# A change to a kernel

A Trainium2 kernel in Tile. Each change is traced through the code before it is run; then its result is given, and at the end why.

## The reference

~~~python
import numpy as np
def setup_inputs():
    num_nodes, num_edges, dim = 4096, 65536, 128
    src = np.random.randint(0, num_nodes, size=num_edges)
    dst = np.random.randint(0, num_nodes, size=num_edges)
    return {
        "node_features": np.random.randn(num_nodes, dim).astype(np.float32),
        "edge_index_src": src.astype(np.int32),
        "edge_index_dst": dst.astype(np.int32),
    }
def reference(node_features: np.ndarray, edge_index_src: np.ndarray,
              edge_index_dst: np.ndarray) -> np.ndarray:
    num_nodes, dim = node_features.shape
    output = np.zeros((num_nodes, dim), dtype=np.float32)
    for i in range(len(edge_index_src)):
        output[edge_index_dst[i]] += node_features[edge_index_src[i]]
    return output
import numpy as _np_drawn
_drawn = setup_inputs
def setup_inputs():
    _np_drawn.random.seed(219964988)
    return _drawn()
~~~

## The kernel

This version passes the check below.

~~~python
from contextlib import ExitStack
import concourse.bass as bass
import concourse.tile as tile
from concourse import bass_utils, mybir
from concourse._compat import with_exitstack
from concourse.masks import make_identity, make_lower_triangular
P = 128
F32 = mybir.dt.float32
F32R = mybir.dt.float32r
BF16 = mybir.dt.bfloat16
I32 = mybir.dt.int32
U16 = mybir.dt.uint16
OP = mybir.AluOpType
AX = mybir.AxisListType
NB = 32
NCH = 24
NJ = 22
NH = NCH // 2
NQ = NCH // 4
QH = NQ // 2
CODE0 = 0x2000
BIG = 4096.0
GROUPS = (4,) * 8
WARM = 38
LATER = (1, 3)
WHOLE = (1, 2)
STEPS = {1: (1, 1), 3: (2,), 4: (2,), 5: (2,)}
for _g in range(3, 8):
    for _s in (4 * _g - 10, 4 * _g - 9, 4 * _g - 8, 4 * _g - 4, 4 * _g - 3):
        STEPS[_s] = STEPS.get(_s, ()) + (_g,)
WIN = ((0, 7, 0, 64), (7, 14, 4, 100), (14, NJ, 20, P))
@with_exitstack
def kernel_body(
    ctx: ExitStack,
    tc: tile.TileContext,
    node_features: bass.AP,
    edge_index_src: bass.AP,
    edge_index_dst: bass.AP,
    out: bass.AP,
):
    nc = tc.nc
    N, D = node_features.shape
    E = edge_index_src.shape[0]
    T = E // P
    src32 = edge_index_src.tensor.reshape([E]).bitcast(I32)
    dst32 = edge_index_dst.tensor.reshape([E]).bitcast(I32)
    cst = ctx.enter_context(tc.tile_pool(name="cst", bufs=1))
    flagp = ctx.enter_context(tc.tile_pool(name="flagp", bufs=1))
    fmax = flagp.tile([P, 16], F32, name="fmax")
    flag_i = flagp.tile([1, 1], I32, name="flag_i")
    ident = cst.tile([P, P], F32, name="ident")
    make_identity(nc, ident[:])
    with ExitStack() as fast:
        fast.enter_context(tc.manual_schedule())
        _fast(fast, tc, node_features, src32, dst32, out, ident, fmax, flag_i, T)
    over = nc.values_load(flag_i[0:1, 0:1], min_val=0, max_val=1)
    with tc.If(over > 0):
        _general(tc, node_features, edge_index_src, edge_index_dst, out, ident)
def _fast(ctx, tc, X, src32, dst32, out, ident, fmax, flag_i, T):
    nc = tc.nc
    V, S, G, PE = nc.vector, nc.scalar, nc.gpsimd, nc.tensor
    COPY = mybir.ActivationFunctionType.Copy
    RELU = mybir.ActivationFunctionType.Relu
    sb1 = ctx.enter_context(tc.tile_pool(name="sb1", bufs=1))
    sb2 = ctx.enter_context(tc.tile_pool(name="sb2", bufs=2))
    ps = ctx.enter_context(tc.tile_pool(name="ps", bufs=2, space=bass.MemoryType.PSUM))
    NT = NCH * NJ
    raw = sb1.tile([P, 5 * NT], I32, name="raw", tag="c1")
    rawd = raw[:, :2 * NT].rearrange("p (t w) -> p t w", w=2)
    raws = raw[:, 2 * NT:4 * NT].rearrange("p (t w) -> p t w", w=2)
    code_i = raw[:, 4 * NT:].bitcast(U16)[:, :NT]
    sblk_i = raw[:, 4 * NT:].bitcast(U16)[:, NT:]
    QN = [(T // 4 + NQ - 1 - q) // NQ for q in range(NQ)]
    runs = [(0, 1), (1, 2), (2, NQ)]
    assert QN[0] <= NJ and sum(QN) * 4 == T
    assert all(QN[q] == QN[a] for a, b in runs for q in range(a, b))
    for a, b in runs:
        at, n = 8 * sum(QN[:a]), 4 * QN[a]
        for queue, of, to in ((nc.sync, dst32, rawd), (nc.scalar, src32, raws)):
            queue.dma_start(
                out=to.rearrange("p (q n) w -> p q n w", q=NQ)[:, a:b, :n],
                in_=bass.AP(of, at, [[2 * T, P], [2 * n, b - a], [2, n], [1, 2]]))
    for t, v in ((rawd, 4096), (raws, 0)):
        for a, b in runs:
            if QN[a] < NJ:
                V.memset(t.rearrange("p (q n) w -> p q n w", q=NQ)[:, a:b, 4 * QN[a]:], v)
    NX = 4
    BX = NB // NX
    xft = sb1.tile([P, NX, BX, P], F32, name="xf", tag="F")
    xf = [xft[:, i] for i in range(NX)]
    def load_x():
        V.memset(xft[:, :, 0, :1], 0.0)
        for i in range(NX):
            nc.sync.dma_start(out=xf[i], in_=X[i * BX * P:(i + 1) * BX * P, :].rearrange(
                "(s p) f -> p s f", p=P))
    identb = sb1.tile([P, P], BF16, name="identb")
    before = sb1.tile([P, P], BF16, name="before")
    ones = sb1.tile([P, P], BF16, name="ones")
    early2 = sb1.tile([P, 2 * P], BF16, name="early2")
    early = early2[:, :P]
    lists = sb1.tile([P, 4], BF16, name="lists")
    dests = sb1.tile([P, 4], BF16, name="dests")
    minus = sb1.tile([P, 1], F32, name="minus")
    one = sb1.tile([P, 1], F32, name="one")
    iota = sb1.tile([P, P], U16, name="iota")
    iotas = sb1.tile([P, P], U16, name="iotas")
    G.memset(ones[:], 1.0)
    p1 = [sb1.tile([P, 2, NJ, P], BF16, name=f"p1{i}", tag=f"t2{i}") for i in range(2)]
    for t in p1:
        for j0, j1, m0, m1 in WIN:
            if m0 > 0:
                V.memset(t[:, :, j0:j1, :m0], 0.0)
            if m1 < P:
                V.memset(t[:, :, j0:j1, m1:], 0.0)
    V.tensor_copy(out=identb[:], in_=ident[:])
    def keep_busy(n):
        psw = ps.tile([P, 512], F32, name="psw", tag="psA", bufs=4)
        for i in range(n):
            PE.matmul(out=psw[:, :P], lhsT=ones[:], rhs=ones[:], start=True, stop=True)
    keep_busy(WARM)
    loaded = sb1.tile([P, 1], F32, name="loaded")
    S.activation(out=loaded[:], in_=ones[:, :1], func=RELU)
    G.affine_select(out=before[:], in_=ones[:], pattern=[[1, P]], base=0,
                    channel_multiplier=-1, compare_op=OP.is_gt, fill=0.0)
    G.affine_select(out=early[:], in_=before[:], pattern=[[1, P]], base=0,
                    channel_multiplier=-1, compare_op=OP.not_equal, fill=BIG)
    G.memset(early2[:, P:], 1.0)
    G.memset(minus[:], -BIG)
    G.memset(one[:], 1.0)
    G.iota(iota[:], pattern=[[1, P]], base=0, channel_multiplier=0)
    G.iota(iotas[:], pattern=[[1, P]], base=CODE0 >> 7, channel_multiplier=0)
    iota4 = sb1.tile([P, NB, 4], U16, name="iota4")
    G.iota(iota4[:], pattern=[[1, NB], [0, 4]], base=1, channel_multiplier=0)
    iotax = sb1.tile([P, NB // 2, 2], U16, name="iotax")
    G.iota(iotax[:], pattern=[[2, NB // 2], [-1, 2]], base=1, channel_multiplier=0)
    psi = ps.tile([P, 4, P // 2], I32, name="psi", tag="psi", bufs=1)
    V.tensor_copy(out=psi[:, 0], in_=iota[:].bitcast(I32))
    def selectors():
        with nc.allow_low_precision(reason="zeros and ones"):
            for t, by in ((lists, "p (k b) -> p k b"), (dests, "p (b k) -> p k b")):
                V.tensor_reduce(out=t[:], in_=identb[:].rearrange(by, k=4), op=OP.add, axis=AX.X)
    def more_iotas(which):
        for i, t in which:
            V.tensor_copy(out=psi[:, i, :t.shape[1] // 2], in_=t.bitcast(I32))
    piota, piotas = psi[:, 0].bitcast(U16), psi[:, 1].bitcast(U16)
    pswap = psi[:, 3].bitcast(U16)
    p2a = sb1.tile([P, 2, NCH, P], BF16, name="p2a")
    NL = NJ * 4
    d_lo = raw[:, :2 * NT].bitcast(U16).rearrange("p (t w) -> p t w", w=4)[:, :, 0]
    s_lo = raw[:, 2 * NT:4 * NT].bitcast(U16).rearrange("p (t w) -> p t w", w=4)[:, :, 0]
    kd = sb1.tile([P, NQ, NL, 2], U16, name="kd", tag="K0")
    kab = sb1.tile([P, NQ, NL], F32, name="kab", tag="K1")
    def by_quad(t):
        return t.rearrange("p (q j l) -> p q j l", q=NQ, l=4)
    def dst_keys(q):
        V.tensor_single_scalar(
            out=kd[:, q].rearrange("p (j l) k -> p j l k", l=4),
            in_=by_quad(d_lo)[:, q, :, :, None].to_broadcast([P, NJ, 4, 2]),
            scalar=7, op=OP.logical_shift_right)
    def codes():
        V.tensor_scalar(out=code_i, in0=s_lo, scalar1=127, scalar2=7,
                        op0=OP.bitwise_and, op1=OP.logical_shift_left)
        V.scalar_tensor_tensor(out=code_i, in0=d_lo, scalar=127, in1=code_i,
                               op0=OP.bitwise_and, op1=OP.bitwise_or)
        V.tensor_single_scalar(out=sblk_i, in_=s_lo, scalar=7, op=OP.logical_shift_right)
    def words(a, b):
        ts = slice(a * NL, b * NL)
        to = kab[:].rearrange("p q n -> p (q n)")
        for dt, k, v, bias in ((U16, 1, code_i, CODE0), (BF16, 0, sblk_i, 1)):
            S.activation(out=to.bitcast(dt).rearrange("p (n k) -> p n k", k=2)[:, ts, k],
                         in_=v[:, ts], func=COPY, bias=float(bias))
    xr = [sb1.tile([P, NB // 2, 2, P], F32R, name=f"xr{h}") for h in range(2)]
    def x_part(i, v, hs=(0, 1)):
        blks = slice(i % 2 * BX, (i % 2 + 1) * BX)
        if v == 0:
            S.copy(out=xr[i // 2][:, blks, 0, :], in_=xf[i])
        else:
            for h in hs:
                bs = slice(i % 2 * BX + h * BX // 2, i % 2 * BX + (h + 1) * BX // 2)
                G.tensor_tensor(out=xr[i // 2][:, bs, 1, :], op=OP.subtract,
                                in0=xf[i][:, h * BX // 2:(h + 1) * BX // 2],
                                in1=xr[i // 2][:, bs, 0, :])
    oh1, sums, rank1, v1 = {}, {}, {}, {}
    def onehot(dst, keys2, n, m=P, io=None, m0=0):
        io = (piota if io is None else io)[:, None, m0:m0 + m].to_broadcast([P, n, m])
        V.tensor_tensor(
            out=dst.rearrange("p i (m k) -> p i m k", k=2),
            in0=io.rearrange("p i (m k) -> p i m k", k=2),
            in1=keys2[:, :, None, :].to_broadcast([P, n, m // 2, 2]), op=OP.is_equal)
    def oh1q(q):
        return oh1[q // 2][:, q % 2]
    def buckets1(q):
        if q % 2 == 0:
            oh1[q // 2] = sb1.tile([P, 2, NL, NB], BF16, name="oh1", tag=f"o{q // 2}")
        onehot(oh1q(q), kd[:, q], NL, NB, io=pswap if q % 2 else piota)
    def column_sums1(q):
        pst = ps.tile([P, 512], F32, name="pst", tag=("ps2", "pso")[q % 2], bufs=1)
        for j in range(NJ):
            PE.matmul(out=pst[:, j:j + 1],
                      lhsT=oh1q(q)[:, 4 * j:4 * j + 4, :].rearrange("p l b -> p (l b)"),
                      rhs=ones[:, :1], start=True, stop=True)
        sums[q] = pst
    def scan(q):
        pst = sums[q]
        if q == 0:
            sums[q] = sb1.tile([P, NJ], BF16, name="sums1")
        else:
            sums[q] = sb2.tile([P, NJ], F32, name="sums")
        V.tensor_tensor_scan(out=sums[q][:], data0=ones[:, :NJ], data1=pst[:, :NJ],
                             initial=-BIG if q else 0.0, op0=OP.mult, op1=OP.add)
    def before_by_two(oh, cum, biases):
        psc = ps.tile([P, 512], F32, name="psc", tag="psA", bufs=4)
        for i in range(len(biases)):
            at = 2 * i * P
            PE.matmul(out=psc[:, at:at + 2 * P], lhsT=oh[:, 2 * i], rhs=early2[:],
                      start=True, stop=False)
            PE.matmul(out=psc[:, at + P:at + 2 * P], lhsT=oh[:, 2 * i + 1], rhs=early2[:, :P],
                      start=False, stop=True)
        for i, bias in enumerate(biases):
            S.activation(out=cum[:, 2 * i:2 * i + 2].rearrange("p j e -> p (j e)"),
                         in_=psc[:, 2 * i * P:2 * (i + 1) * P], func=RELU, bias=bias)
    def counts_by_two(q):
        cum = sb1.tile([P, NJ, P], BF16, name="cum", tag=f"c{q % 2}")
        col = oh1q(q).rearrange("p (j l) b -> p j (l b)", l=4)
        for j0 in range(0, NJ, 4):
            js = range(j0, min(j0 + 4, NJ))
            before_by_two(col[:, j0:js.stop], cum[:, j0:js.stop],
                          [sums[q][:, j - 1:j] if j else minus[:] for j in js[::2]])
            yield
        psr = ps.tile([P, 512], F32, name="psr", tag="psA", bufs=4)
        for j in range(NJ):
            PE.matmul(out=psr[:, 4 * j:4 * j + 4], lhsT=cum[:, j], rhs=lists[:],
                      start=True, stop=True)
        take_ranks(q, psr)
    def take_ranks(q, psr):
        rank1[q] = sb2.tile([P, 4, NJ, 2], BF16, name="rank1", bufs=3)
        for k in range(2):
            S.copy(out=rank1[q][:, :, :, k], in_=psr[:, :NL].rearrange("p (j l) -> p l j", l=4))
    def counts(q):
        cum = sb1.tile([P, NB, NL], BF16, name="cum", tag=f"c{q % 2}")
        for j0 in range(0, NJ, 4):
            n = min(4, NJ - j0)
            psc = ps.tile([P, 512], F32, name="psc", tag="psA", bufs=4)
            PE.matmul(out=psc[:, :n * P], lhsT=early[:],
                      rhs=oh1q(q)[:, 4 * j0:4 * (j0 + n), :].rearrange("p t b -> p (t b)"),
                      start=True, stop=j0 + n == 1)
            for j in range(max(j0, 1), j0 + n):
                PE.matmul(out=psc[:, (j - j0) * P:(j - j0 + 1) * P],
                          lhsT=sums[q][:, j - 1:j].to_broadcast([P, P]), rhs=identb[:],
                          start=False, stop=j == j0 + n - 1)
            S.activation(out=cum[:, :, 4 * j0:4 * (j0 + n)], func=RELU, bias=minus[:],
                         in_=psc[:, :n * P].rearrange("p (t b) -> p b t", b=NB))
            yield
        psr = ps.tile([P, 512], F32, name="psr", tag="psA", bufs=4)
        for b in range(NB):
            PE.matmul(out=psr[:, :NL], lhsT=identb[:], rhs=cum[:, b, :],
                      start=b == 0, stop=b == NB - 1)
        take_ranks(q, psr)
    def count(q, n=99):
        for _ in range(n):
            next(counting[q], None)
    counting = [counts_by_two(q) if q else counts(q) for q in range(NQ)]
    def spread1(q):
        v1[q] = sb1.tile([P, NL, NB], F32, name="v1", tag=f"A{q % 2}")
        for l in range(4):
            G.tensor_tensor(out=v1[q][:, l::4], in0=oh1q(q)[:, l::4], op=OP.mult,
                            in1=kab[:, q, l::4, None].to_broadcast([P, NJ, NB]))
    def place(q):
        at = (q % 2 * QH + q // 2) * 4
        return slice(at, at + 4)
    sa = sb1.tile([P, NCH, NB], BF16, name="sa")
    sbk = sb1.tile([P, NCH, NB], BF16, name="sbk")
    def move1(q, meanwhile):
        tag, bufs = ("psA", 4) if q == NQ - 2 else ("misc", 1)
        psm = ps.tile([P, 512], F32, name="psm", tag=tag, bufs=bufs)
        for l in range(4):
            t = p1[l // 2]
            n = QN[q]
            for j0, j1, m0, m1 in WIN:
                j1 = min(j1, n)
                onehot(t[:, l % 2, j0:j1, m0:m1], rank1[q][:, l, j0:j1], j1 - j0, m1 - m0, m0=m0)
            meanwhile(l)
            for j in range(n):
                PE.matmul(out=psm[:, l * 64:(l + 1) * 64], lhsT=t[:, l % 2, j, :],
                          rhs=v1[q][:, 4 * j + l].bitcast(BF16),
                          start=j == 0, stop=j == n - 1)
        pv = psm[:, :256].rearrange("p (l b k) -> p l b k", l=4, k=2)
        S.copy(out=sbk[:, place(q), :], in_=pv[:, :, :, 0])
        S.copy(out=sa[:, place(q), :], in_=pv[:, :, :, 1])
    done = []
    def evacuate(k, pso):
        res = sb2.tile([P, 512], F32, name="res")
        S.copy(out=res[:], in_=pso[:])
        done.append((k, res))
    def finish():
        for k, res in done:
            psx = ps.tile([P, 512], F32, name="psx", tag="misc", bufs=1)
            for i in range(4):
                PE.transpose(psx[:, i * P:(i + 1) * P], res[:, i * P:(i + 1) * P], ident[:])
            rows = sb2.tile([P, 4, P], F32, name="rows", bufs=1)
            S.copy(out=rows[:].rearrange("p i f -> p (i f)"), in_=psx[:])
            nc.sync.dma_start(
                out=out[4 * k * P:4 * (k + 1) * P, :].rearrange("(i p) f -> p i f", p=P),
                in_=rows[:])
        done.clear()
    def leave(k, pso):
        res = sb2.tile([P, 512], F32, name="res")
        rows = sb2.tile([P, 4, P], F32, name="rows", bufs=1)
        parts = [(0, S.copy, nc.sync, "misc"), (1, V.tensor_copy, nc.scalar, "ps2")]
        for h, copy, _, _ in parts:
            copy(out=res[:, h * 256:(h + 1) * 256], in_=pso[:, h * 256:(h + 1) * 256])
        for h, copy, queue, tag in parts:
            psx = ps.tile([P, 512], F32, name="psx", tag=tag, bufs=1)
            for i in range(2):
                at = (2 * h + i) * P
                PE.transpose(psx[:, i * P:(i + 1) * P], res[:, at:at + P], ident[:])
            copy(out=rows[:, 2 * h:2 * h + 2].rearrange("p i f -> p (i f)"), in_=psx[:, :256])
            queue.dma_start(
                out=out[(4 * k + 2 * h) * P:(4 * k + 2 * h + 2) * P, :].rearrange(
                    "(i p) f -> p i f", p=P), in_=rows[:, 2 * h:2 * h + 2])
    dst_keys(0)
    buckets1(0)
    load_x()
    column_sums1(0)
    keep_busy(6)
    more_iotas([(1, iotas[:]), (2, iota4[:].rearrange("p s k -> p (s k)"))])
    scan(0)
    selectors()
    more_iotas([(3, iotax[:].rearrange("p s k -> p (s k)"))])
    for q in range(1, NQ):
        dst_keys(q)
    codes()
    buckets1(1)
    count(0, 4)
    words(0, 1)
    spread1(0)
    count(0, 2)
    words(1, NQ)
    keep_busy(16)
    column_sums1(1)
    spread1(1)
    buckets1(2)
    count(0)
    scan(1)
    column_sums1(2)
    buckets1(3)
    count(1, 6)
    scan(2)
    column_sums1(3)
    keys2 = {}
    p2b = [p2a[:, 0], p2a[:, 1]]
    rank2 = sb1.tile([P, len(GROUPS), 2, NCH, 2, 2], BF16, name="rank2")
    T0 = {}
    def start0():
        T0["o"] = sb1.tile([P, NCH, NB, 4], BF16, name="oh0", tag="oh0")
        both = sb1.tile([P, 2, NCH, NB, 4], BF16, name="vc0", tag="o0")
        T0["v"], T0["c"] = both[:, 0], both[:, 1]
        T0["s"] = sb1.tile([P, NCH], F32, name="sums0")
        T0["r"] = rank2[:, 0]
        T0["p"] = ps.tile([P, 512], F32, name="pst0", tag="pso", bufs=1)
        T0["x"] = ps.tile([P, 512], F32, name="ps0", tag="ps2", bufs=1)
    def keys0(q):
        cs = place(q)
        V.tensor_tensor(
            out=T0["o"][:, cs], op=OP.is_equal,
            in0=psi[:, 2].bitcast(U16).rearrange("p (s k) -> p s k", k=4)[
                :, None].to_broadcast([P, 4, NB, 4]),
            in1=sbk[:, cs, None, :4].to_broadcast([P, 4, NB, 4]))
    def payloads0(q):
        cs = place(q)
        G.tensor_tensor(
            out=T0["v"][:, cs], in0=T0["o"][:, cs], op=OP.mult,
            in1=sa[:, cs, None, :4].to_broadcast([P, 4, NB, 4]))
    def sums0(q):
        cs = place(q)
        for c in range(cs.start, cs.stop):
            PE.matmul(out=T0["p"][:, c:c + 1], rhs=ones[:, :1], start=True, stop=True,
                      lhsT=T0["o"][:, c].rearrange("p s k -> p (s k)"))
    def scan0(q):
        cs = slice(place(q).start // NH * NH, place(q).stop)
        V.tensor_tensor_scan(out=T0["s"][:, cs], data0=ones[:, :cs.stop - cs.start], initial=-BIG,
                             data1=T0["p"][:, cs], op0=OP.mult, op1=OP.add)
    def counts0(q):
        cs = place(q)
        before_by_two(T0["o"][:, cs].rearrange("p c s k -> p c (s k)"),
                      T0["c"][:, cs].rearrange("p c s k -> p c (s k)"),
                      [T0["s"][:, c - 1:c] if c % NH else minus[:]
                       for c in range(cs.start, cs.stop, 2)])
    def ranks0(cs, psr, halves=1):
        n = cs.stop - cs.start
        psr = psr[:, :halves * 4 * n]
        to = T0["r"].rearrange("p j (h c) u k -> p h c j u k", h=2)
        h0 = cs.start // NH
        at = slice(cs.start % NH, cs.start % NH + n)
        for h in range(halves):
            for c in range(n):
                PE.matmul(out=psr[:, 4 * (n * h + c):4 * (n * h + c) + 4], rhs=dests[:],
                          lhsT=T0["c"][:, (h0 + h) * NH + at.start + c].rearrange("p s k -> p (s k)"),
                          start=True, stop=True)
        for h in range(halves):
            for k in range(2):
                S.copy(out=to[:, h0 + h, at, :, :, k],
                       in_=psr[:, 4 * n * h:4 * n * (h + 1)].rearrange(
                           "p (c j u) -> p c j u", j=2, u=2))
    def ranks0_apart(cs):
        ranks0(cs, ps.tile([P, 512], F32, name="psr0", tag="psA", bufs=4))
    def pair_onehot(t, r, cs):
        onehot(t[:, cs].rearrange("p c (u m) -> p (c u) m", u=2),
               r[:, cs].rearrange("p c u k -> p (c u) k"), 2 * (cs.stop - cs.start), 64)
    def permute0(j, cs):
        pair_onehot(p2b[j], T0["r"][:, j], cs)
    def permuted0(j, spans):
        for c in [c for span in spans for c in range(span.start, span.stop)]:
            at = (c // NH * 2 + j) * 64
            PE.matmul(out=T0["x"][:, at:at + 64], lhsT=p2b[j][:, c, :],
                      rhs=T0["v"][:, c, :, 2 * j:2 * j + 2], start="x0" not in T0,
                      stop=c == last0.stop - 1, skip_group_check=True)
            T0["x0"] = True
    def take_pairs(pa, x):
        x = x.rearrange("p (a j s u) -> p a j s u", a=2, j=2, u=2)
        d = pa.rearrange("p (s j a) -> p a j s", j=2, a=2)
        S.copy(out=d[:64], in_=x[:64, :, :, :, 0])
        for a in range(2):
            S.copy(out=d[64:, 1 - a], in_=x[64:, a, :, :, 1])
    def put_keys(k, pa):
        ks = [sb2.tile([P, 4 * NB, 2], U16, name=n) for n in ("slo2", "dlo2")]
        pau = pa.bitcast(U16).rearrange("p (n w) -> p n w", w=2)[:, :, 1:].to_broadcast([P, 4 * NB, 2])
        for t, arg, op in zip(ks, (7, 127), (OP.logical_shift_right, OP.bitwise_and)):
            V.tensor_single_scalar(out=t[:], in_=pau, scalar=arg, op=op)
        keys2[k] = ks
    last0 = place(NQ - 1)
    EARLY0 = (slice(0, 8), slice(NH, NH + 8))
    def beside(q, l):
        if (q, l) == (2, 2):
            start0()
            keys0(0)
            keys0(1)
        if (q, l) == (2, 3):
            sums0(0)
            sums0(1)
        if (q, l) == (3, 0):
            scan0(0)
            scan0(1)
            counts0(0)
            counts0(1)
        if (q, l) in ((3, 2), (4, 2), (5, 2)):
            keys0(q - 1)
        if (q, l) in ((3, 3), (4, 3), (5, 3)):
            sums0(q - 1)
        if (q, l) in ((4, 0), (5, 0)):
            scan0(q - 2)
            counts0(q - 2)
        if (q, l) == (5, 0):
            for p in range(4):
                payloads0(p)
        if (q, l) == (5, 1):
            x_part(2, 0)
        if (q, l) == (5, 2):
            ranks0(EARLY0[0], T0["x"][:, 384:], 2)
            x_part(0, 1, (0,))
            payloads0(4)
        if (q, l) == (5, 3):
            x_part(3, 0)
    def during(q):
        def step(l):
            beside(q, l)
            if l == 0:
                if 1 <= q < NQ - 3:
                    column_sums1(q + 3)
                return
            if l == 1 and q + 1 < NQ:
                count(q + 1)
            if l == 1:
                if q + 3 < NQ:
                    scan(q + 3)
            if q + 2 < NQ:
                count(q + 2, 2)
        return step
    for q in range(NQ):
        if q == NQ - 1:
            p2c = sb1.tile([P, 2, NCH, P], BF16, name="p2c", tag="o2")
            p2b += [p2c[:, 0], p2c[:, 1]]
        move1(q, during(q))
        if q + 4 < NQ:
            buckets1(q + 4)
        if q in (3, 4):
            x_part(q - 3, 0)
        if q + 2 < NQ:
            spread1(q + 2)
    first = [sum(GROUPS[:g]) for g in range(len(GROUPS))]
    owed = {}
    def pass2(g):
        d0 = first[g]
        T2 = {}
        def tiles():
            T2["o"] = sb1.tile([P, NCH, NB, 4], BF16, name="oh2", tag=("o1", "c0")[g % 2])
        def flat(k, h=None):
            t = T2[k][:].rearrange("p c s k -> p c (s k)")
            return t if h is None else t.rearrange("p (h c) w -> p h c w", h=2)
        def counted():
            T2["c"] = sb1.tile([P, NCH, NB, 4], BF16, name="cum2", tag=("o0", "oh0")[g % 2])
        def buckets(c0=0, c1=NCH):
            if "o" not in T2:
                tiles()
            V.tensor_tensor(
                out=T2["o"][:, c0:c1], op=OP.is_equal,
                in0=psi[:, 2].bitcast(U16).rearrange("p (s k) -> p s k", k=4)[
                    :, None].to_broadcast([P, c1 - c0, NB, 4]),
                in1=sbk[:, c0:c1, None, d0:d0 + 4].to_broadcast([P, c1 - c0, NB, 4]))
        def payloads():
            T2["v"] = sb1.tile([P, NCH, NB, 4], BF16, name="v2", tag=("F", "c1")[g % 2])
            for c in range(0, NCH, 4):
                G.tensor_tensor(out=T2["v"][:, c:c + 4], in0=T2["o"][:, c:c + 4], op=OP.mult,
                                in1=sa[:, c:c + 4, None, d0:d0 + 4].to_broadcast([P, 4, NB, 4]))
        def two_chunks():
            T2["t"] = sb1.tile([P, NH, P], BF16, name="two2", tag="two2")
            oh = flat("o").rearrange("p (i t) w -> p i t w", t=2)
            for i in range(0, NH, 4):
                G.tensor_tensor(out=T2["t"][:, i:i + 4], in0=oh[:, i:i + 4, 0],
                                in1=oh[:, i:i + 4, 1], op=OP.add)
        def before_all():
            counted()
            psb = ps.tile([P, 512], F32, name="psb", tag="misc", bufs=1)
            of = T2["t"] if "t" in T2 else flat("o")
            n = of.shape[1] // 2
            for c in range(2 * n):
                h = c // n
                PE.matmul(out=psb[:, h * P:(h + 1) * P], lhsT=before[:], rhs=of[:, c],
                          start=c % n == 0, stop=c % n == n - 1)
            S.copy(out=flat("c", 2)[:, :, 0], in_=psb[:, :2 * P].rearrange("p (h w) -> p h w", h=2))
        def running():
            cum, oh = flat("c", 2), flat("o", 2)
            for c in range(1, NH):
                G.tensor_tensor(out=cum[:, :, c], in0=cum[:, :, c - 1], in1=oh[:, :, c - 1], op=OP.add)
        def running_by_two():
            cum = flat("c", 2)
            two = T2["t"][:].rearrange("p (h i) w -> p h i w", h=2)
            for i in range(1, NH // 2):
                G.tensor_tensor(out=cum[:, :, 2 * i], in0=cum[:, :, 2 * i - 2], in1=two[:, :, i - 1],
                                op=OP.add)
            cum, oh = [flat(k).rearrange("p (i t) w -> p i t w", t=2) for k in "co"]
            for i in range(0, NH, 4):
                G.tensor_tensor(out=cum[:, i:i + 4, 1], in0=cum[:, i:i + 4, 0],
                                in1=oh[:, i:i + 4, 0], op=OP.add)
        def masked():
            for c in range(0, NCH, 4):
                G.tensor_tensor(out=flat("c")[:, c:c + 4], in0=flat("c")[:, c:c + 4],
                                in1=flat("o")[:, c:c + 4], op=OP.mult)
        def halves():
            if g in WHOLE:
                return
            V.tensor_tensor(out=T2["c"][:, :, :NB // 2], in0=T2["c"][:, :, :NB // 2],
                            in1=T2["c"][:, :, NB // 2:], op=OP.add)
        def ranks():
            psr = ps.tile([P, 512], F32, name="psr2", tag="ps2", bufs=1)
            n = NB if g in WHOLE else NB // 2
            for b in range(n):
                PE.matmul(out=psr[:, :4 * NCH], lhsT=identb[:], rhs=T2["c"][:, :, b, :],
                          start=b == 0, stop=b == n - 1)
            T2["r"] = rank2[:, g]
            for k in range(2):
                S.copy(out=T2["r"][:, :, :, :, k],
                       in_=psr[:, :4 * NCH].rearrange("p (c j u) -> p j c u", j=2, u=2))
        def permutations(j):
            pair_onehot(p2b[d0 // 2 % 4 + j], T2["r"][:, j], slice(0, NCH))
        def permuted(j):
            if j == 0:
                T2["ps2"] = ps.tile([P, 512], F32, name="ps2", tag="ps2", bufs=1)
            ps2 = T2["ps2"]
            for c in range(NCH):
                at = (c // NH * 2 + j) * 64
                PE.matmul(out=ps2[:, at:at + 64], lhsT=p2b[d0 // 2 % 4 + j][:, c, :],
                          rhs=T2["v"][:, c, :, 2 * j:2 * j + 2],
                          start=c % NH == 0, stop=c % NH == NH - 1)
            if j == 1:
                take_pairs(ps2[:, 8 * NB:8 * NB + P], ps2[:, :8 * NB])
        def quad_keys():
            put_keys(g, T2["ps2"][:, 8 * NB:8 * NB + P])
        def column_sums():
            T2["p"] = ps.tile([P, 512], F32, name="pst2", tag="misc", bufs=1)
            for c in range(NCH):
                PE.matmul(out=T2["p"][:, c:c + 1], lhsT=flat("o")[:, c], rhs=ones[:, :1],
                          start=True, stop=True)
        def sums_to_each():
            T2["s"] = sb2.tile([P, NCH], BF16, name="sums2")
            for h in range(2):
                cs = slice(h * NH, (h + 1) * NH)
                V.tensor_tensor_scan(out=T2["s"][:, cs], data0=ones[:, :NH], initial=0.0,
                                     data1=T2["p"][:, cs], op0=OP.mult, op1=OP.add)
        def counts():
            counted()
            for c0 in range(0, NCH, 4):
                yield
                psc = ps.tile([P, 512], F32, name="psc2", tag="psA", bufs=4)
                cs = [c for c in range(c0, c0 + 4) if c % NH]
                PE.matmul(out=psc[:], lhsT=early[:], start=True, stop=False,
                          rhs=flat("o")[:, c0:c0 + 4].rearrange("p c w -> p (c w)"))
                for c in cs:
                    PE.matmul(out=psc[:, (c - c0) * P:(c - c0 + 1) * P],
                              lhsT=T2["s"][:, c - 1:c].to_broadcast([P, P]), rhs=identb[:],
                              start=False, stop=c == cs[-1])
                S.activation(out=flat("c")[:, c0:c0 + 4].rearrange("p c w -> p (c w)"),
                             in_=psc[:], func=RELU, bias=minus[:])
        def each(*fs):
            return lambda: [f() for f in fs]
        pairs = [(lambda: permutations(0), lambda: permuted(0)),
                 (lambda: permutations(1), lambda: permuted(1), quad_keys)]
        if g == 1:
            return [(buckets, payloads, column_sums), (sums_to_each, counts),
                    (halves, ranks)] + pairs
        if g == 2:
            return [(buckets, before_all),
                    (each(running, lambda: x_part(3, 1), masked), payloads),
                    (halves, ranks)] + pairs
        both = tuple(each(*fs) for fs in zip(*[p[:2] for p in pairs])) + pairs[1][2:]
        ahead = owed.pop(g - 1, lambda: None)
        fs = [running_by_two, masked]
        if g in (3, 4):
            owed[g] = payloads
        else:
            fs.append(payloads)
        return [(each(buckets, two_chunks, ahead),), (lambda: None, before_all), (each(*fs),),
                (halves, ranks), both]
    def onehots(slot):
        oh = sb1.tile([P, 2, 4 * 8, P], BF16, name="oh", tag=f"t2{slot % 2}")
        at = slot % 4 * 32
        parts = ((0, 16), (16, 16)) if slot < 5 else ((0, 32),)
        for i, n in ((0, 8), (8, 8), (16, 16)) if slot == 0 else parts:
            if i == 16 and slot == 0:
                buckets_2()
            for k, io in ((0, piotas), (1, piota)):
                onehot(oh[:, k, i:i + n], keys2[slot // 4][k][:, at + i:at + i + n], n, io=io)
        return oh
    def blocks(k, oh, a):
        psa = ps.tile([P, 512], F32, name="psa", tag="psA", bufs=4)
        for i in range(4):
            PE.matmul(out=psa[:, i * P:(i + 1) * P], lhsT=oh[:, 0, 4 * k + i, :],
                      rhs=oh[:, 1, 4 * k + i, :], start=True, stop=True)
        S.copy(out=a[:, k, :], in_=psa[:])
    def product(k, slot, a, pso):
        s = slot % 4 * 8 + k
        for v in range(2):
            PE.matmul(out=pso[:], lhsT=xr[s // 16][:, s % 16, v, :], rhs=a[:, k, :],
                      start=s == 0 and v == 0, stop=s == NB - 1 and v == 1)
    def flag():
        ng = len(GROUPS)
        full = sb1.tile([P, NCH * NB], BF16, name="full", tag="o0")
        V.tensor_single_scalar(out=full[:], in_=sbk[:].rearrange("p c b -> p (c b)"), scalar=0.5,
                               op=OP.is_gt)
        V.tensor_reduce(out=fmax[:, ng:ng + 1], in_=full[:], op=OP.add, axis=AX.X)
        V.tensor_reduce(out=fmax[:, :ng], op=OP.max, axis=AX.X,
                        in_=rank2[:].rearrange("p g j c u k -> p g (j c u) k")[..., 0])
        V.tensor_scalar(out=fmax[:, :ng], in0=fmax[:, :ng], scalar1=63.5, scalar2=float(2 * P * T),
                        op0=OP.is_gt, op1=OP.mult)
        fall = sb1.tile([P, 1], F32, name="fall")
        V.tensor_reduce(out=fall[:], in_=fmax[:, :ng + 1], op=OP.add, axis=AX.X)
        return fall
    def flag_of_all(fall):
        psf = ps.tile([P, 512], F32, name="psf", tag="misc", bufs=1)
        PE.matmul(out=psf[:1, :1], lhsT=fall[:], rhs=one[:], start=True, stop=True)
        V.tensor_single_scalar(out=flag_i[:], in_=psf[:1, :1], scalar=float(P * T),
                               op=OP.not_equal)
    todo = [[]] + [pass2(g) for g in range(1, len(GROUPS))]
    def run(fs):
        for f in fs:
            f()
    buckets_1, payloads_1, column_sums_1 = todo[1].pop(0)
    sums_1, counts_1 = todo[1].pop(0)
    halves_1, ranks_1 = todo[1].pop(0)
    buckets_2, before_all_2 = todo[2].pop(0)
    running_2, payloads_2 = todo[2].pop(0)
    scan0(4)
    counts0(4)
    keep_busy(12)
    for cs in EARLY0:
        permute0(0, cs)
    keys0(NQ - 1)
    payloads0(NQ - 1)
    x_part(0, 1, (1,))
    sums0(NQ - 1)
    x_part(1, 1)
    buckets_1(8, 12)
    scan0(NQ - 1)
    counts0(NQ - 1)
    ranks0_apart(place(4))
    permuted0(0, EARLY0)
    ranks0_apart(last0)
    for cs in EARLY0:
        permute0(1, cs)
    permuted0(1, EARLY0)
    for cs in (place(4), last0):
        for j in range(2):
            permute0(j, cs)
            permuted0(j, (cs,))
    buckets_1(0, 8)
    pa0 = T0["x"][:, 8 * NB:8 * NB + P]
    take_pairs(pa0, T0["x"][:, :8 * NB])
    buckets_1(12, NCH)
    payloads_1()
    x_part(2, 1)
    keep_busy(18)
    column_sums_1()
    keep_busy(4)
    put_keys(0, pa0)
    sums_1()
    counting_1 = counts_1()
    next(counting_1)
    oh = onehots(0)
    slots = NB
    prev, pso = None, None
    late = {}
    for slot in range(slots):
        for f in late.pop(slot, ()):
            f()
        steps = [todo[g].pop(0) for g in STEPS.get(slot, ())]
        late[slot + 2] = [f for st in steps for f in st[2:]]
        cur = oh
        if slot + 1 < slots:
            oh = onehots(slot + 1)
        if slot == 0:
            halves_1()
        if slot - 1 not in LATER and slot != 1:
            run(st[0] for st in steps)
        a = sb1.tile([P, 8, 4 * P], F32R, name="a", tag=f"A{slot % 2}")
        if slot % 4 == 0:
            pso = ps.tile([P, 512], F32, name="pso", tag="pso", bufs=1)
        if slot == 0:
            for i in range(2):
                next(counting_1)
            for k in range(4):
                blocks(k, cur, a)
            for k in range(4):
                product(k, slot, a, pso)
                next(counting_1, None)
            before_all_2()
            running_2()
        else:
            for k in range(4):
                blocks(k, cur, a)
        if slot == 1:
            ranks_1()
            run(st[0] for st in steps)
        if slot > 1:
            for k in range(4, 8):
                product(k, *prev)
            if prev[0] % 4 == 3:
                evacuate(prev[0] // 4, prev[2])
        for k in range(4, 8):
            blocks(k, cur, a)
        if slot - 1 in LATER:
            run(later)
            run(st[0] for st in steps)
        if slot == 2:
            payloads_2()
        for k in range(4, 8) if slot == 0 else range(4):
            product(k, slot, a, pso)
        finish()
        later = [st[1] for st in steps if len(st) > 1]
        if slot not in LATER:
            run(later)
        prev = (slot, a, pso)
        if slot == slots - 4:
            fall = flag()
        if slot == slots - 2:
            flag_of_all(fall)
    assert not any(todo[1:])
    for k in range(4, 8):
        product(k, *prev)
    leave(prev[0] // 4, prev[2])
def _general(tc, X, edge_src, edge_dst, out, ident):
    nc = tc.nc
    N, D = X.shape
    E = edge_src.shape[0]
    with ExitStack() as ctx:
        sb = ctx.enter_context(tc.tile_pool(name="gsb", bufs=1))
        ps = ctx.enter_context(tc.tile_pool(name="gps", bufs=1, space=bass.MemoryType.PSUM))
        strictL = sb.tile([P, P], F32, name="strictL")
        make_lower_triangular(nc, strictL[:], val=1.0, diag=False)
        zt = sb.tile([P, D], F32, name="zt")
        nc.vector.memset(zt[:], 0.0)
        for i in range(N // P):
            nc.gpsimd.dma_start(out=out[i * P:(i + 1) * P, :], in_=zt[:])
        idx = []
        for name, e in (("src", edge_src), ("dst", edge_dst)):
            h = e.tensor.reshape([E]).bitcast(I32)
            idx.append(bass.AP(h, 0, [[2 * P, E // P], [2, P], [1, 1]]))
        with tc.For_i(0, E // P, 1) as j:
            src_col = sb.tile([P, 1], I32, name="src_col")
            dst_col = sb.tile([P, 1], I32, name="dst_col")
            nc.gpsimd.dma_start(out=src_col[:], in_=idx[0][bass.ds(j, 1)].rearrange("o p w -> (o p) w"))
            nc.gpsimd.dma_start(out=dst_col[:], in_=idx[1][bass.ds(j, 1)].rearrange("o p w -> (o p) w"))
            rows = sb.tile([P, D], F32, name="rows")
            nc.gpsimd.indirect_dma_start(
                out=rows[:], out_offset=None, in_=X[:, :],
                in_offset=bass.IndirectOffsetOnAxis(ap=src_col[:, :1], axis=0))
            dst_f = sb.tile([P, 1], F32, name="dst_f")
            nc.vector.tensor_copy(out=dst_f[:], in_=dst_col[:])
            dst_t = ps.tile([P, P], F32, name="dst_t")
            nc.tensor.transpose(out=dst_t[:], in_=dst_f[:].to_broadcast([P, P]), identity=ident[:])
            dst_row = sb.tile([P, P], F32, name="dst_row")
            nc.vector.tensor_copy(out=dst_row[:], in_=dst_t[:])
            same = sb.tile([P, P], F32, name="same")
            nc.vector.tensor_tensor(out=same[:], in0=dst_f[:].to_broadcast([P, P]),
                                    in1=dst_row[:], op=OP.is_equal)
            earlier = sb.tile([P, P], F32, name="earlier")
            nc.vector.tensor_tensor(out=earlier[:], in0=same[:], in1=strictL[:], op=OP.mult)
            cnt = sb.tile([P, 1], F32, name="cnt")
            nc.vector.tensor_reduce(out=cnt[:], in_=earlier[:], op=OP.add, axis=AX.X)
            first = sb.tile([P, 1], F32, name="first")
            nc.vector.tensor_single_scalar(out=first[:], in_=cnt[:], scalar=0.0, op=OP.is_equal)
            sums = ps.tile([P, D], F32, name="sums")
            nc.tensor.matmul(out=sums[:], lhsT=same[:], rhs=rows[:], start=True, stop=True)
            m = sb.tile([P, D], F32, name="m")
            nc.vector.tensor_copy(out=m[:], in_=sums[:])
            use_f = sb.tile([P, 1], F32, name="use_f")
            nc.vector.tensor_scalar(out=use_f[:], in0=dst_f[:], scalar1=float(-N), scalar2=None,
                                    op0=OP.add)
            nc.vector.tensor_scalar(out=use_f[:], in0=use_f[:], scalar1=first[:, :1],
                                    scalar2=float(N), op0=OP.mult, op1=OP.add)
            use = sb.tile([P, 1], I32, name="use")
            nc.vector.tensor_copy(out=use[:], in_=use_f[:])
            nc.gpsimd.indirect_dma_start(
                out=out[:, :], out_offset=bass.IndirectOffsetOnAxis(ap=use[:, :1], axis=0),
                in_=m[:], in_offset=None, compute_op=OP.add, bounds_check=N - 1,
                oob_is_err=False)
_INS = ['node_features', 'edge_index_src', 'edge_index_dst']
_OUTS = [((4096, 128), 'float32')]
def kernel(**inputs):
    import numpy as _np
    import concourse.bacc as _bacc
    import concourse.tile as _tile
    from concourse import mybir as _mybir
    from concourse.bass_utils import run_bass_kernel_spmd as _run
    nc = _bacc.Bacc("TRN2", target_bir_lowering=False, num_devices=1)
    arrays, args = {}, []
    for name in _INS:
        a = _np.ascontiguousarray(inputs[name])
        if a.dtype.kind in "iu":
            a = a.astype(_np.int64)
        arrays[f"in_{name}_dram"] = a
        args.append(nc.dram_tensor(f"in_{name}_dram", a.shape, _mybir.dt.from_np(a.dtype), kind="ExternalInput").ap())
    for i, (shape, dtype) in enumerate(_OUTS):
        dt = _mybir.dt.from_np(_np.dtype(dtype))
        args.append(nc.dram_tensor(f"out_{i}_dram", shape, dt, kind="ExternalOutput").ap())
    with _tile.TileContext(nc) as tc:
        kernel_body(tc, *args)
    r = _run(nc, [arrays], core_ids=[0])
    got = tuple(r.results[0][f"out_{i}_dram"] for i in range(len(_OUTS)))
    return got[0]
~~~

## The check

Each version is built for the chip and then run in the instruction-level simulator with its race detector on. The run must end, and the outputs must be finite and agree with the reference within bounds. A version can fail by a data race, a semaphore race, a deadlock, NaN or inf, wrong values, a read of memory that it has not written, or a refusal by the build. The simulator fills memory that was never written with NaN and refuses most reads of bytes that still belong to an earlier tile. Tile gives a tile its slot at its first write; tiles of one tag take their slots in the order in which the code first writes them, while other ready work may be reordered; a deadlock over slots is found when the kernel is built. The race detector takes semaphore waits and drains, with what follows from them, as order. Queue order serves between TensorE's matmuls and transposes, except in the row-tile case below; on another engine it does not order a compute instruction's write after an earlier compute instruction's read, whatever the distance. It also counts as data races, when nothing orders them, two engines on one PSUM bank and 32-partition quadrant, reads included; two matmuls from different row tiles of one tiling mode into one bank and quadrant; and two Pool instructions in which different Q7 cores both read or both write the same 16 partitions, the cores being counted from each operand's start partition. A wait on an engine's compute instruction covers its earlier compute instructions. Most reads of SBUF or PSUM bytes last written under another tensor's name are refused, padding included.

## Change 1, to the kernel above

~~~diff
--- before.py
+++ after.py
@@ -136,12 +136,18 @@
     psi = ps.tile([P, 4, P // 2], I32, name="psi", tag="psi", bufs=1)
     V.tensor_copy(out=psi[:, 0], in_=iota[:].bitcast(I32))
     def selectors():
-        with nc.allow_low_precision(reason="zeros and ones"):
-            for t, by in ((lists, "p (k b) -> p k b"), (dests, "p (b k) -> p k b")):
-                V.tensor_reduce(out=t[:], in_=identb[:].rearrange(by, k=4), op=OP.add, axis=AX.X)
+        G.affine_select(out=lists[:], in_=ones[:, :4], pattern=[[-32, 4]], base=1,
+                        channel_multiplier=1, compare_op=OP.is_gt, fill=0.0)
+        G.affine_select(out=lists[:], in_=lists[:], pattern=[[32, 4]], base=32,
+                        channel_multiplier=-1, compare_op=OP.is_gt, fill=0.0)
+        t, n = identb, P // 2
+        while n >= 4:
+            to = dests if n == 4 else sb1.tile([P, n], BF16, name=f"fold{n}")
+            G.tensor_tensor(out=to[:], in0=t[:, :n], in1=t[:, n:], op=OP.add)
+            t, n = to, n // 2
     def more_iotas(which):
         for i, t in which:
-            V.tensor_copy(out=psi[:, i, :t.shape[1] // 2], in_=t.bitcast(I32))
+            S.copy(out=psi[:, i, :t.shape[1] // 2], in_=t.bitcast(I32))
     piota, piotas = psi[:, 0].bitcast(U16), psi[:, 1].bitcast(U16)
     pswap = psi[:, 3].bitcast(U16)
     p2a = sb1.tile([P, 2, NCH, P], BF16, name="p2a")
@@ -157,12 +163,14 @@
             out=kd[:, q].rearrange("p (j l) k -> p j l k", l=4),
             in_=by_quad(d_lo)[:, q, :, :, None].to_broadcast([P, NJ, 4, 2]),
             scalar=7, op=OP.logical_shift_right)
-    def codes():
-        V.tensor_scalar(out=code_i, in0=s_lo, scalar1=127, scalar2=7,
+    def codes(a, b):
+        ts = slice(a * NL, b * NL)
+        V.tensor_scalar(out=code_i[:, ts], in0=s_lo[:, ts], scalar1=127, scalar2=7,
                         op0=OP.bitwise_and, op1=OP.logical_shift_left)
-        V.scalar_tensor_tensor(out=code_i, in0=d_lo, scalar=127, in1=code_i,
+        V.scalar_tensor_tensor(out=code_i[:, ts], in0=d_lo[:, ts], scalar=127, in1=code_i[:, ts],
                                op0=OP.bitwise_and, op1=OP.bitwise_or)
-        V.tensor_single_scalar(out=sblk_i, in_=s_lo, scalar=7, op=OP.logical_shift_right)
+        V.tensor_single_scalar(out=sblk_i[:, ts], in_=s_lo[:, ts], scalar=7,
+                               op=OP.logical_shift_right)
     def words(a, b):
         ts = slice(a * NL, b * NL)
         to = kab[:].rearrange("p q n -> p (q n)")
@@ -205,7 +213,7 @@
         if q == 0:
             sums[q] = sb1.tile([P, NJ], BF16, name="sums1")
         else:
-            sums[q] = sb2.tile([P, NJ], F32, name="sums")
+            sums[q] = sb2.tile([P, NJ], F32, name="sums", bufs=3)
         V.tensor_tensor_scan(out=sums[q][:], data0=ones[:, :NJ], data1=pst[:, :NJ],
                              initial=-BIG if q else 0.0, op0=OP.mult, op1=OP.add)
     def before_by_two(oh, cum, biases):
@@ -318,33 +326,35 @@
             queue.dma_start(
                 out=out[(4 * k + 2 * h) * P:(4 * k + 2 * h + 2) * P, :].rearrange(
                     "(i p) f -> p i f", p=P), in_=rows[:, 2 * h:2 * h + 2])
+    selectors()
     dst_keys(0)
     buckets1(0)
     load_x()
     column_sums1(0)
     keep_busy(6)
-    more_iotas([(1, iotas[:]), (2, iota4[:].rearrange("p s k -> p (s k)"))])
+    more_iotas([(1, iotas[:]), (2, iota4[:].rearrange("p s k -> p (s k)")),
+                (3, iotax[:].rearrange("p s k -> p (s k)"))])
+    codes(0, 2)
+    words(0, 2)
+    spread1(0)
     scan(0)
-    selectors()
-    more_iotas([(3, iotax[:].rearrange("p s k -> p (s k)"))])
-    for q in range(1, NQ):
+    dst_keys(1)
+    buckets1(1)
+    spread1(1)
+    for q in range(2, NQ):
         dst_keys(q)
-    codes()
-    buckets1(1)
-    count(0, 4)
-    words(0, 1)
-    spread1(0)
-    count(0, 2)
-    words(1, NQ)
-    keep_busy(16)
+    count(0, 6)
     column_sums1(1)
-    spread1(1)
+    scan(1)
+    codes(2, NQ)
+    keep_busy(8)
     buckets1(2)
+    count(1, 2)
     count(0)
-    scan(1)
     column_sums1(2)
+    words(2, NQ)
     buckets1(3)
-    count(1, 6)
+    count(1, 4)
     scan(2)
     column_sums1(3)
     keys2 = {}
@@ -615,7 +625,7 @@
         both = tuple(each(*fs) for fs in zip(*[p[:2] for p in pairs])) + pairs[1][2:]
         ahead = owed.pop(g - 1, lambda: None)
         fs = [running_by_two, masked]
-        if g in (3, 4):
+        if g in (3, 4, 5):
             owed[g] = payloads
         else:
             fs.append(payloads)
~~~

### Trace

1. The diff, in order.
 - `selectors`: `lists` comes from two Pool `affine_select`s. `dests` comes from a chain of Pool adds with new sb1 tiles `fold64`, `fold32`, `fold16`, `fold8`.
 - `more_iotas`: the writes into PSUM tile `psi` move from V to S.
 - `codes(a, b)`: now works on a range of `raw` (tag `c1`).
 - `scan`: `sums` gets `bufs=3` in sb2.
 - Start sequence: `selectors()` is first; `codes(0, 2)`, `words(0, 2)` and both `spread1` calls come early; `codes(2, NQ)`, `words(2, NQ)`, `scan(1)` and `count(1, 2)` are moved. Tags `c0`, `c1`, `A0`, `A1`, `ps2`, `pso`, `psA` and `o1` are touched.
 - `owed`: g = 5 also postpones `payloads` (v2, tag `c1`).

2. `lists`. First select: 1 + p - 32k > 0 keeps p >= 32k. Second: 32 + 32k - p > 0 keeps p < 32k + 32. Entry (p, k) is 1 exactly when p // 32 == k, as the reduction over "p (k b)" gave. Operands are SBUF only, with `ones` written by `G.memset` and `lists` by the first select. The in-place select keeps each core on its own 16 partitions. Closed by those two inequalities.

3. `dests`. n = 64 adds identb[:, :64] and identb[:, 64:]. Then n = 32, 16, 8 fold again, and n = 4 writes `dests` from `fold8` (width 8). n becomes 2 and the loop ends. The result is 1 where p % 4 == k. `identb` is written by V before `selectors()` is called. Each fold tile is named apart, and their slots take 256 bytes per partition. All values are 0 or 1, exact in bf16.

4. `psi` on ScalarE. Does fp32 computation damage packed U16 pairs seen as I32? The largest pair is in `iotas`: 64..191, so 191 * 65536 + 190 = 12,517,566, below 2^24 = 16,777,216. `iota4` and `iotax` are far smaller. Every integer is exact. The output has 4-byte elements, which the Trainium skill (PSUM) requires for a ScalarE write. The widths are 64, 64 and 16 words, as before.

5. Bank conflict on `psi`: V reads `psi[:, 0]` in `buckets1(0)`, while S writes `psi[:, 1]` in the same bank. Both go through one tensor, and Tile serializes two engines on one bank within a tensor. `buckets1(1)` reads `pswap`, written in the earlier `more_iotas` call. Closed.

6. Ranges. NL = 88, NQ = 6, NT = 528. `codes(0, 2)` writes columns 0..175 of `code_i` and `sblk_i`; `words(0, 2)` reads the same. `spread1(0)` reads kab[:, 0] and `spread1(1)` reads kab[:, 1], both written. `codes(2, NQ)` covers 176..527, read by `words(2, NQ)`. `spread1(2)` is first called after `move1(0)`, later than that. No unwritten read.

7. PSUM tags at the start. `column_sums1(0)` takes `ps2`, freed by `scan(0)`. `column_sums1(1)` takes `pso`, freed by `scan(1)`, now directly after it. `column_sums1(2)` takes `ps2` and `column_sums1(3)` takes `pso`; both are already free. `sums` with three slots holds q = 1, 2, 3 without waiting. `scan(0)` precedes `count(0, 6)`, and `scan(1)` precedes `count(1, 2)`.

8. SBUF tags of the count tiles. `counts_by_two` has `cum = sb1.tile([P, NJ, P], BF16, name="cum", tag=f"c{q % 2}")`. For q = 1 that is tag `c1`, and sb1 has `bufs=1`. Who holds `c1` before? `raw = sb1.tile([P, 5 * NT], I32, name="raw", tag="c1")`. The first write of cum(1) therefore has to wait for the release of `raw`, which depends on every access of `raw`.
 - Before the change, `words(1, NQ)`, the last reader of `raw`, came before `count(1, 6)`. `dst_keys` and `codes` were earlier too.
 - After it, the order is `codes(2, NQ)`, `keep_busy(8)`, `buckets1(2)`, `count(1, 2)`, `count(0)`, `column_sums1(2)`, `words(2, NQ)`.
 
 `count(1, 2)` runs the generator's first two trips, j0 = 0 and 4. Each calls `before_by_two`, whose `S.activation(out=cum[...])` writes cum(1). The first of them is the first write.

9. Does `words(2, NQ)` really touch `raw`? Its inputs are `v[:, ts]` with v = `code_i` and `sblk_i`, defined as `raw[:, 4 * NT:].bitcast(U16)[:, :NT]` and `[:, NT:]`. Yes: two S activations with ts = 176..527. Both are on ScalarE, behind the cum(1) activations of `count(1, 2)` in the written order.

10. The cycle: cum(1)'s activation on S waits for slot `c1`; slot `c1` waits for `words(2, NQ)`; `words(2, NQ)` stands behind that activation on S. Could the scheduler lift `words(2, NQ)` over the blocked activation? Its own inputs would be ready. But the block is under `fast.enter_context(tc.manual_schedule())`, whose body is not printed. The name and the `keep_busy` fillers placed between steps indicate that the written order is kept. Then nothing breaks the cycle. If ready work could pass, this spot would go through.

11. Tag `c0`: cum(0) is first written in `count(0, 6)`, with no earlier holder in the start sequence. `v1` on `A0` and `A1` also meets no earlier holder. No second cycle appears there.

12. `owed` for g = 5. `pass2(5)` stores its `payloads` and `pass2(6)` pops it. STEPS gives g = 5 the slots 10, 11, 12, 16, 17, and g = 6 starts at 14. `payloads` of g = 5 runs at 14, and its v2 is read at 17. Its `oh2` is on `o1`, next taken by g = 7 at 18. v2 on `c1` was last read by g = 3 at slot 9. Closed.

13. Weighing. The selectors, the psi copies, the ranges and the postponed payloads hold. The fault is the single slot of tag `c1`: `count(1, 2)` begins a new tile there before the last reads of `raw`. With the written order kept, the slot wait can never be met, on every run, and the build should report a deadlock. The remaining doubt is whether the manual schedule allows ready work to pass.

Verdict before the run: it deadlocks (chance of passing: 8 in 100).

### Result

The version deadlocked.

~~~text
DeadlockException: Deadlock detected!
Tile cum_328 (needed by I-334, InstActivation from kernel.py::228) is waiting for a slot of tag 'c1' of pool 'sb1' (bufs=1); all of that tag's slots are held by raw_79.
Tile psc_412 (needed by I-413, InstMatmult from kernel.py::223) is waiting for a slot of tag 'psA' of pool 'ps' (bufs=4); all of that tag's slots are held by psc_329, psc_336, psc_405, psr_343.
If the tiles on a line above must be live at the same time, raise bufs= for their tag or give some of them another tag.
  line 855, in kernel: with _tile.TileContext(nc) as tc:
~~~

## Trying a fix

Steps 8 to 10 found this: `cum_328` is the cum(1) tile of `count(1, 2)`, `raw_79` the holder of `c1`, still owed its reads by `words(2, NQ)`. The `psA` line follows from the stalled activations. The repair must put those reads before `count(1, 2)`.

~~~diff
--- before.py
+++ after.py
@@ -350,8 +350,8 @@
     keep_busy(8)
     buckets1(2)
+    words(2, NQ)
     count(1, 2)
     count(0)
     column_sums1(2)
-    words(2, NQ)
     buckets1(3)
     count(1, 4)
~~~

Every access of `raw` now precedes the first write of cum(1), and `words(2, NQ)` waits only for `codes(2, NQ)`, which needs nothing from cum(1). The activations can then run and free the `psA` slots. No tile is added by the patch. A later fault that the deadlock hid remains possible, such as one in the postponed payloads of g = 5, but the order of their slots speaks against it. Chance of passing: 88 in 100.

The patched version passed the check.

The run confirms that the written order now frees `c1` in time; the patched version was not run on a chip. The patch cures the fault. That the repair "must put those reads before `count(1, 2)`" is too strong: the message also offers another tag or more slots, which would take cum(1) off the slot of `raw`; no run tried that. It gives up the late place of `words(2, NQ)`: the activations of `count(1, 2)` now stand behind it on ScalarE. "waits only for `codes(2, NQ)`" is too strong, since it also follows the activations of `count(0, 6)` there. No run tested the other hunks alone.

## Why change 1 failed

A slot of a single-slot tag passes on only after the last access of its holder, reads through views included; the deadlock and the passing repair bear this out. In the kernel before the change, `words(1, NQ)` preceded `count(1, 6)`, and that order protected the shared tag.

On a chip. The build stops while the instructions are being ordered, so no program exists and nothing reaches a chip.

The trace in hindsight. The verdict was right. Steps 8 to 10 decided it.

Step 12 is false in "Its `oh2` is on `o1`": `("o1", "c0")[g % 2]` gives `c0` for g = 5. The next user of `c0` is still g = 7, at slot 4 * 7 - 10 = 18, after the last read of this `oh2` by the postponed `payloads` at slot 14, so that check still closes.

Step 10 rested on the unprinted body of `manual_schedule()`, inferred from its name and the fillers. The result settles that doubt for this spot: `words(2, NQ)` was not lifted past the blocked activation.

The trace did not foresee the `psA` line, which is a consequence. It named no second fault, and the passing run of the patched version showed none.

To carry over. When a change to a manually scheduled kernel moves the first write of a tile earlier, or an access of the tile whose slot it takes later, list the accesses of that earlier tile, through views too, and check that none of them waits, by queue order or for data, on any engine, for that write or for work that stands behind it.
